# A change to a kernel

A Trainium2 kernel in Tile. Each change is traced through the code before it is run; then its result is given, and at the end why.

## The inputs

From the reference program:

~~~python
D_MODEL = 1024
BATCH = 1
SEQ = 512
DEPTH = 2
GRID_W = 64
Q_BLOCK = 128
ROPE_THETA = 10000.0
EPS = 1e-6
GQA_HEADS = 8
GQA_KV_HEADS = 2
GQA_GROUP = GQA_HEADS // GQA_KV_HEADS
GQA_HEAD_DIM = 64
GQA_WIDTH = GQA_HEADS * GQA_HEAD_DIM
GQA_KV_WIDTH = GQA_KV_HEADS * GQA_HEAD_DIM
MLA_HEADS = 8
MLA_Q_RANK = 256
MLA_KV_RANK = 128
MLA_NOPE_DIM = 64
MLA_ROPE_DIM = 32
MLA_V_DIM = 64
MLA_QK_DIM = MLA_NOPE_DIM + MLA_ROPE_DIM
MLA_WIDTH = MLA_HEADS * MLA_V_DIM
MIX_WIDTH = GQA_WIDTH + MLA_WIDTH
IN_SIZES = (GQA_WIDTH, GQA_KV_WIDTH, GQA_KV_WIDTH, MLA_Q_RANK, MLA_KV_RANK + MLA_ROPE_DIM)
IN_WIDTH = sum(IN_SIZES)
IN_OFFSETS = tuple(int(v) for v in np.cumsum(IN_SIZES)[:-1])
MEM_TOKENS = 256
MEM_HEADS = 4
MEM_HEAD_DIM = 128
MEM_WIDTH = MEM_HEADS * MEM_HEAD_DIM
N_EXPERTS = 16
EXPERT_FF = 512
EC_CAPACITY_FACTOR = 2
kernel_name = "hybrid_gqa_mla_memxattn_ecmoe_encoder"
_drawn_inputs = setup_inputs
def setup_inputs(seed: int = 0) -> dict:
    key = jax.random.key(seed)
    ks = iter(jax.random.split(key, 32))
    L = DEPTH
    def w(shape, fan_in):
        return jax.random.normal(next(ks), shape, jnp.float32) * fan_in ** -0.5
    def gain(shape):
        return 1.0 + 0.02 * jax.random.normal(next(ks), shape, jnp.float32)
    return {
        "x": jax.random.normal(next(ks), (BATCH, SEQ, D_MODEL), jnp.float32),
        "mem": jax.random.normal(next(ks), (BATCH, MEM_TOKENS, D_MODEL), jnp.float32),
        "ln_mix": gain((L, D_MODEL)),
        "w_in": w((L, D_MODEL, IN_WIDTH), D_MODEL),
        "gqa_q_norm": gain((L, GQA_HEAD_DIM)),
        "gqa_k_norm": gain((L, GQA_HEAD_DIM)),
        "mla_q_norm": gain((L, MLA_Q_RANK)),
        "mla_kv_norm": gain((L, MLA_KV_RANK)),
        "w_q_b": w((L, MLA_Q_RANK, MLA_HEADS * MLA_QK_DIM), MLA_Q_RANK),
        "w_kv_b": w((L, MLA_KV_RANK, MLA_HEADS * (MLA_NOPE_DIM + MLA_V_DIM)), MLA_KV_RANK),
        "out_norm_gqa": gain((L, GQA_WIDTH)),
        "out_norm_mla": gain((L, MLA_WIDTH)),
        "w_o": w((L, MIX_WIDTH, D_MODEL), MIX_WIDTH),
        "ln_mem": gain((L, D_MODEL)),
        "ln_mem_kv": gain((L, D_MODEL)),
        "w_mem_q": w((L, D_MODEL, MEM_WIDTH), D_MODEL),
        "w_mem_kv": w((L, D_MODEL, 2 * MEM_WIDTH), D_MODEL),
        "w_mem_o": w((L, MEM_WIDTH, D_MODEL), MEM_WIDTH),
        "ln_ffn": gain((L, D_MODEL)),
        "w_router": w((L, D_MODEL, N_EXPERTS), D_MODEL),
        "w_gate": w((L, N_EXPERTS, D_MODEL, EXPERT_FF), D_MODEL),
        "w_up": w((L, N_EXPERTS, D_MODEL, EXPERT_FF), D_MODEL),
        "w_down": w((L, N_EXPERTS, EXPERT_FF, D_MODEL), EXPERT_FF),
        "ln_final": gain((D_MODEL,)),
    }
def setup_inputs(seed=0):
    import zlib
    import numpy as np
    out = dict(_drawn_inputs(seed))
    spreads = {}
    factors = {'gqa_q_norm': 4.102,
     'gqa_k_norm': 3.811,
     'mla_q_norm': 3.646,
     'out_norm_gqa': 3.047,
     'out_norm_mla': 3.247,
     'ln_mem': 8.0,
     'ln_mem_kv': 8.0,
     'ln_ffn': 3.802,
     'ln_final': 2.922}
    for name, (base, spread) in spreads.items():
        noise = np.random.default_rng([zlib.crc32(name.encode()), seed]).standard_normal(out[name].shape)
        drawn = base * np.exp(spread * noise) if base else spread * noise
        out[name] = __import__('jax').numpy.asarray(drawn.astype(out[name].dtype))
    for name, factor in factors.items():
        out[name] = (out[name] * factor).astype(out[name].dtype)
    return out
~~~

## The kernel

This version passes the check below. Parts that the changes do not touch are left out, as marked.

~~~python
from contextlib import ExitStack
import numpy as np
import concourse.bass as bass
import concourse.tile as tile
from concourse import mybir
from concourse._compat import with_exitstack
F32 = mybir.dt.float32
F32R = mybir.dt.float32r
AF = mybir.ActivationFunctionType
ALU = mybir.AluOpType
AX = mybir.AxisListType
PSUM = bass.MemoryType.PSUM
P = 128
D = 1024
S = 512
L = 2
NB = S // P
ND = D // P
EPS = 1e-6
NE = 16
CAP = 64
FF = 512
EW_KEEP = 1
EW_A = 10
EW_B = 4
P_BUFS = 5
B4 = 10
LA = 4
@with_exitstack
def kernel_body(ctx: ExitStack, tc: tile.TileContext, a: dict, out: bass.AP):
    nc = tc.nc
    const = ctx.enter_context(tc.tile_pool(name="const", bufs=1))
    ew = ctx.enter_context(tc.tile_pool(name="ew", bufs=EW_KEEP))
    ps = ctx.enter_context(tc.tile_pool(name="ps", bufs=8, space=PSUM))
    uid = [0]
    def nm(s):
        uid[0] += 1
        return f"{s}_{uid[0]}"
    def bank():
        return ps.tile([P, 512], F32, tag="ps", name=nm("ps"))
    x = const.tile([P, NB, D], F32, name="x")
    for b in range(NB):
        nc.sync.dma_start(x[:, b, :], a["x"][b * P:(b + 1) * P, :])
    ident = const.tile([P, P], F32, name="ident")
    nc.sync.dma_start(ident, a["ident"])
    gains = const.tile([P, L, 43], F32, name="gains")
    nc.sync.dma_start(gains, a["gains"])
    mhalf = const.tile([P, 16], F32, name="mhalf")
    nc.gpsimd.memset(mhalf, -0.5)
    ones = const.tile([P, 1], F32, name="ones")
    nc.gpsimd.memset(ones, 1.0)
    qkg = const.tile([P, L, 128], F32, name="qkg")
    rope_m = const.tile([P, 2, NB, 32], F32, name="rope_m")
    wr = const.tile([P, L, ND, NE], F32, name="wr")
    iota = const.tile([P, CAP], F32, name="iota")
    ident_r = const.tile([P, P], F32R, name="ident_r")
    def late_constants():
        nc.sync.dma_start(qkg, a["qkg"])
        nc.sync.dma_start(rope_m, a["rope_m"])
        nc.sync.dma_start(wr, a["wr"])
        nc.sync.dma_start(iota, a["iota"])
        nc.vector.tensor_copy(ident_r, ident)
    G_MIX, G_MEM, G_MKV, G_FFN, G_CQ, G_CKV, G_OG, G_OM = 0, 8, 16, 24, 32, 34, 35, 39
    def gain(l, base, i):
        return gains[:, l, base + i:base + i + 1]
    def rstd(pool, ss, n, width, tag="rs"):
        v = pool.tile([P, n], F32, tag=tag + "v", name=nm("var"), bufs=2)
        nc.vector.tensor_scalar(v, ss, 1.0 / width, EPS, op0=ALU.mult, op1=ALU.add)
        r = pool.tile([P, n], F32, tag=tag, name=nm("rstd"), bufs=2)
        nc.gpsimd.tensor_tensor(out=r, in0=v, in1=mhalf[:, :n], op=ALU.pow)
        return r
    def split(dst_hi, dst_lo, src, scale=1.0):
        if isinstance(scale, float) and scale == 1.0:
            nc.scalar.copy(dst_hi, src)
            nc.vector.tensor_tensor(out=dst_lo, in0=src, in1=dst_hi.bitcast(F32), op=ALU.subtract)
        else:
            nc.scalar.activation(dst_hi, src, AF.Copy, scale=scale)
            nc.vector.scalar_tensor_tensor(out=dst_lo, in0=src, scalar=scale, in1=dst_hi.bitcast(F32),
                                           op0=ALU.mult, op1=ALU.subtract)
    class Weights:
        def __init__(self, pool, chunks):
            self.pool, self.chunks, self.made, self.i = pool, chunks, [], 0
        def get(self):
            while len(self.made) < min(self.i + 2, len(self.chunks)):
                src, nk, n = self.chunks[len(self.made)]
                raw = self.pool.tile([P, 2, 512], F32, tag="raw", name=nm("raw"), bufs=3)
                hi = self.pool.tile([P, 2, 512], F32R, tag="whi", name=nm("whi"), bufs=2)
                lo = self.pool.tile([P, 2, 512], F32R, tag="wlo", name=nm("wlo"), bufs=2)
                nc.sync.dma_start(raw[:, :nk, :n], src)
                split(hi[:, :nk, :n], lo[:, :nk, :n], raw[:, :nk, :n])
                self.made.append((hi, lo))
            self.i += 1
            return self.made[self.i - 1]
    def mm3(o, lh, ll, rh, rl, start, stop):
        nc.tensor.matmul(o, lh, rh, start=start, stop=False)
        nc.tensor.matmul(o, ll, rh, start=False, stop=False)
        nc.tensor.matmul(o, lh, rl, start=False, stop=stop)
    def square_sum(ss, src, n):
        j = const.tile([P, 512], mybir.dt.bfloat16, tag="junk", name=nm("junk"), bufs=1)
        nc.scalar.activation(j[:, :n], src, AF.Square, accum_out=ss)
    class Norm:
        def __init__(self, src):
            self.src = src
            self.ss = const.tile([P, NB, 2], F32, tag="nss", name=nm("nss"), bufs=2)
        def half(self, b, n):
            square_sum(self.ss[:, b, n:n + 1], self.src(b)[:, n * 512:(n + 1) * 512], 512)
        def rstd(self, b, r=None):
            v = const.tile([P, 2], F32, tag="nv", name=nm("nv"), bufs=2)
            nc.vector.tensor_scalar(v[:, 0:1], self.ss[:, b, 0:1], 1.0 / D, EPS, op0=ALU.mult, op1=ALU.add)
            nc.vector.scalar_tensor_tensor(out=v[:, 1:2], in0=self.ss[:, b, 1:2], scalar=1.0 / D, in1=v[:, 0:1],
                                           op0=ALU.mult, op1=ALU.add)
            if r is None:
                r = const.tile([P, 1], F32, tag="nr", name=nm("nr"), bufs=4)
            nc.gpsimd.tensor_tensor(out=r, in0=v[:, 1:2], in1=mhalf[:, :1], op=ALU.pow)
            return r
        def apply(self, b, dst):
            nc.vector.tensor_scalar(dst, self.src(b), self.rstd(b), None, op0=ALU.mult)
    def x_norm():
        return Norm(lambda b: x[:, b, :])
    def softmax_exp(pool, s, n, groups=1):
        m = pool.tile([P, groups], F32, tag="smm", name=nm("smm"), bufs=6)
        nc.vector.tensor_reduce(out=m, in_=s.rearrange("p (g n) -> p g n", g=groups), axis=AX.X, op=ALU.max, negate=True)
        p = pool.tile([P, 512], F32, tag="P", name=nm("P"), bufs=P_BUFS)
        z = pool.tile([P, groups], F32, tag="smz", name=nm("smz"), bufs=6)
        for g in range(groups):
            nc.scalar.activation(p[:, g * n:(g + 1) * n], s[:, g * n:(g + 1) * n], AF.Exp,
                                 bias=m[:, g:g + 1], accum_out=z[:, g:g + 1])
        return p, z
    def softmax_div(pool, p, z, n, groups=1):
        rz = pool.tile([P, groups], F32, tag="smr", name=nm("smr"), bufs=6)
        nc.vector.reciprocal(out=rz, in_=z)
        for g in range(groups):
            pg = p[:, g * n:(g + 1) * n]
            nc.vector.tensor_scalar(pg, pg, rz[:, g:g + 1], None, op0=ALU.mult)
    ks2 = [[2 * i, 2 * i + 1] for i in range(4)]
    next_norm = x_norm()
    for b in range(NB):
        for n in range(2):
            next_norm.half(b, n)
    for l in range(L):
        core_s, mix_s = ExitStack(), ExitStack()
        cp = core_s.enter_context(tc.tile_pool(name=f"core{l}", bufs=1, reuse_waits="tile"))
        ap = mix_s.enter_context(tc.tile_pool(name=f"mix{l}", bufs=1, reuse_waits="tile"))
        def b4(shape, dt, n):
            return cp.tile(shape, dt, tag="b4", name=nm(n), bufs=B4)
# ... lines 146 to 154 left out
        W = Weights(cp, chunks)
        def gemm_tok(his, los, ks, n, mid=(), post=()):
            acc = [bank() for _ in range(NB)]
            nk = sum(len(k) for k in ks)
            for ci, kk in enumerate(ks):
# ... lines 160 to 166 left out
                if ci in post:
                    post[ci]()
            return acc
        def transposed(xn, nblk, base, kper):
            his, los = [], []
            for d in range(ND):
                if d % kper == 0:
                    th = b4([P, kper, nblk * P], F32R, "hTh")
                    tl = b4([P, kper, nblk * P], F32R, "hTl")
                pt = bank()
                for b in range(nblk):
                    nc.tensor.transpose(pt[:, b * P:(b + 1) * P], xn(b)[:, d * P:(d + 1) * P], ident)
                split(th[:, d % kper, :], tl[:, d % kper, :], pt[:, :nblk * P], gain(l, base, d))
                his.append(th[:, d % kper, :])
                los.append(tl[:, d % kper, :])
            return his, los
        def x_transposed(norm, base):
            xn = cp.tile([P, NB, D], F32, tag="xn", name=nm("xn"))
            for b in range(NB):
                norm.apply(b, xn[:, b, :])
            return transposed(lambda b: xn[:, b, :], NB, base, 2)
        his, los = x_transposed(next_norm, G_MIX)
        tabs = {}
        def rope_tables():
            if l == 0:
                late_constants()
            rope_g = ap.tile([P, 2, NB, 64], F32, tag="rope", name=nm("rope_g"))
            nc.sync.dma_start(rope_g, a["rope_g"])
            for nme, goff, sc in (("q", 0, 0.125), ("k", 64, 1.0)):
                g1 = ap.tile([P, 64], F32, tag="g1" + nme, name=nm("g1"))
                nc.gpsimd.tensor_scalar(g1, qkg[:, l, goff:goff + 64], sc, None, op0=ALU.mult)
                tcos = ap.tile([P, NB, 64], F32, tag="tc" + nme, name=nm("tc"))
                tsin = ap.tile([P, NB, 64], F32, tag="ts" + nme, name=nm("ts"))
                nc.gpsimd.tensor_tensor(out=tcos, in0=rope_g[:, 0], in1=g1.unsqueeze(1).broadcast_to([P, NB, 64]),
                                        op=ALU.mult)
                for hf in range(2):
                    o = slice(hf * 32, hf * 32 + 32)
                    i = slice(32 - hf * 32, 64 - hf * 32)
                    nc.gpsimd.tensor_tensor(out=tsin[:, :, o], in0=rope_g[:, 1, :, o],
                                            in1=g1[:, i].unsqueeze(1).broadcast_to([P, NB, 32]), op=ALU.mult)
                tabs[nme] = (tcos, tsin)
        qk = ap.tile([P, NB, 640], F32, tag="u12", name=nm("qk"))
        vg = ap.tile([P, NB, 128], F32, tag="vg", name=nm("vg"))
        cq = ap.tile([P, NB, 416], F32, tag="cq", name=nm("cq"))
        def rope_heads(pt, b, h0, nh, tab):
            w = nh * 64
            j = ap.tile([P, 384], F32, tag="rsq", name=nm("rsq"))
            nc.scalar.square(j[:, :w], pt)
            ss = ap.tile([P, 8], F32, tag="rss", name=nm("rss"), bufs=2)
            nc.vector.tensor_reduce(out=ss[:, :nh], in_=j[:, :w].rearrange("p (h d) -> p h d", d=64), axis=AX.X,
                                    op=ALU.add)
            r = rstd(ap, ss[:, :nh], nh, 64, tag=f"rr{nh}")
            tcos, tsin = tab
            pv = pt.rearrange("p (h d) -> p h d", d=64)
            t1 = ap.tile([P, 384], F32, tag="rt1", name=nm("rt1"), bufs=2)
            t1v = t1[:, :w].rearrange("p (h d) -> p h d", d=64)
            nc.vector.tensor_tensor(out=t1v, in0=pv, in1=tcos[:, b:b + 1, :].broadcast_to([P, nh, 64]), op=ALU.mult)
            t2 = ap.tile([P, 384], F32, tag="rt2", name=nm("rt2"), bufs=2)
            t2v = t2[:, :w].rearrange("p (h d) -> p h d", d=64)
            for hf in range(2):
                o = slice(hf * 32, hf * 32 + 32)
                i = slice(32 - hf * 32, 64 - hf * 32)
                nc.vector.tensor_tensor(out=t2v[:, :, o], in0=pv[:, :, i],
                                        in1=tsin[:, b:b + 1, o].broadcast_to([P, nh, 32]), op=ALU.mult)
            nc.gpsimd.tensor_tensor(out=t1[:, :w], in0=t1[:, :w], in1=t2[:, :w], op=ALU.add)
            dst = qk[:, b, h0 * 64:h0 * 64 + w].rearrange("p (h d) -> p h d", d=64)
            nc.vector.tensor_tensor(out=dst, in0=t1v, in1=r.unsqueeze(2).broadcast_to([P, nh, 64]), op=ALU.mult)
        acc_a = gemm_tok(his, los, ks2, 384, post={0: rope_tables})
        acc_b = gemm_tok(his, los, ks2, 384, post={
            b: lambda b=b: rope_heads(acc_a[b][:, 0:384], b, 0, 6, tabs["q"]) for b in range(NB)})
        def evac_b(b):
            rope_heads(acc_b[b][:, 128:256], b, 8, 2, tabs["k"])
            rope_heads(acc_b[b][:, 0:128], b, 6, 2, tabs["q"])
            nc.scalar.copy(vg[:, b, :], acc_b[b][:, 256:384])
        class Unit:
            pass
        def stage_a(u):
            u.p, u.z = softmax_exp(cp, u.pair.score(u.r, u.qb), S)
        def stage_a2(u):
            softmax_div(cp, u.p, u.z, S)
        def stage_b(u):
            if u.w % 4 == 0:
                u.pair.pt = [b4([P, NB, 256], F32, "PT") for _ in range(2)]
            u.pt = u.pair.pt
            pt = bank()
            for tb in range(NB):
                nc.tensor.transpose(pt[:, tb * P:(tb + 1) * P], u.p[:, tb * P:(tb + 1) * P], ident)
            qs = slice(u.qb % 2 * P, u.qb % 2 * P + P)
            nc.scalar.copy(u.pt[u.r][:, :, qs], pt.rearrange("p (t q) -> p t q", t=NB))
# ... lines 256 to 268 left out
        class Group:
            def __init__(self, gbase, norm=None):
                self.gbase, self.norm, self.h, self.l, self.sq = gbase, norm, [], [], None
            def add(self, o):
                t = b4([P, 2, S], F32R, "oT")
                split(t[:, 0, :], t[:, 1, :], o, gain(l, self.gbase, len(self.h)))
                self.h.append(t[:, 0, :])
                self.l.append(t[:, 1, :])
                s2 = ap.tile([P, S], F32, tag="osq", name=nm("osq"), bufs=2)
                nc.scalar.square(s2, o)
                if self.sq is None:
                    self.sq = s2
                else:
                    nc.gpsimd.tensor_tensor(out=self.sq, in0=self.sq, in1=s2, op=ALU.add)
# ... lines 283 to 301 left out
            def pieces(self):
                return [lambda n=n, b=b: self.block(n, b) for n in range(2) for b in range(NB)]
# ... lines 304 to 308 left out
        mem_norm = x_norm()
        grp_m = Group(G_OM, mem_norm)
        def prep_kk():
            kk = ap.tile([P, 2, 2, S], F32R, tag="k8", name=nm("kk"), bufs=2)
            pk = bank()
            for b in range(NB):
                nc.tensor.transpose(pk[:, b * P:(b + 1) * P], qk[:, b, 512:640], ident)
            for h in range(2):
                src = pk[h * 64:h * 64 + 64, :]
                for r in range(2):
                    split(kk[r * 64:r * 64 + 64, h, 0, :], kk[r * 64:r * 64 + 64, h, 1, :], src)
            st["kk"] = kk
        def prep_q(hp):
            pq = bank()
            for b in range(NB):
                nc.tensor.transpose(pq[:, b * P:(b + 1) * P], qk[:, b, hp * P:(hp + 1) * P], ident)
            t = ap.tile([P, 2, S], F32R, tag="qm4", name=nm("qs"), bufs=4)
            for r in range(2):
                split(t[r * 64:r * 64 + 64, r, :], t[64 - r * 64:128 - r * 64, r, :], pq[r * 64:r * 64 + 64, :])
            st["q", hp] = t
        def pair_g(hp):
            pr = Pair()
            t, kk, kvh = st["q", hp], st["kk"], hp // 2
            def score(r, qb):
                s = bank()
                for i in range(2):
                    nc.tensor.matmul(s, t[:, r, qb * P:(qb + 1) * P], kk[:, kvh, i, :], start=i == 0, stop=i == 1)
                return s
            pr.score, pr.v, pr.grp = score, (lambda r, tb: vg[:, tb, kvh * 64:kvh * 64 + 64]), grp_g
            return pr
        def kr_rows():
            km = ap.tile([P, 2, 2, S], F32R, tag="k8", name=nm("km"), bufs=2)
            pt = bank()
            for b in range(NB):
                nc.tensor.transpose(pt[:96, b * P:(b + 1) * P], cq[:, b, 320:416], ident)
            for i in range(2):
                split(km[64:96, i, 0, :], km[64:96, i, 1, :], pt[64:96, :])
            st.setdefault("km", []).append(km)
# ... lines 347 to 362 left out
        def mla_q(g, b):
            if g == 0 and b == 0:
                st["qm"] = ap.tile([P, NB, 8, 96], F32, tag="u12", name=nm("qm"))
# ... lines 366 to 376 left out
            t1 = ap.tile([P, 4, 32], F32, tag="mt1", name=nm("mt1"), bufs=2)
            t2 = ap.tile([P, 4, 32], F32, tag="mt2", name=nm("mt2"), bufs=2)
# ... lines 379 to 385 left out
        def mla_kv():
            wkh = b4([P, 2, 512], F32R, "wk")
            wvh = b4([P, 2, 512], F32R, "wv")
            raw = b4([P, 2, 512], F32, "kvraw")
            nc.sync.dma_start(raw, a["w_kv_b"][l])
            split(wkh[:, 0, :], wkh[:, 1, :], raw[:, 0, :])
            split(wvh[:, 0, :], wvh[:, 1, :], raw[:, 1, :])
            st["wkh"], st["wvh"] = wkh, wvh
            st["vm"] = ap.tile([P, NB, 512], F32, tag="vm", name=nm("vm"))
        def mla_v(b):
            acc = bank()
            bs = slice(b * P, (b + 1) * P)
            ckvT, wvh, vm = st["ckvT"], st["wvh"], st["vm"]
            mm3(acc, ckvT[:, 0, bs], ckvT[:, 1, bs], wvh[:, 0, :], wvh[:, 1, :], True, True)
            nc.scalar.copy(vm[:, b, :], acc)
        def prep_mk(hp):
            km, wkh, ckvT = st["km"][hp % 2], st["wkh"], st["ckvT"]
            pk = bank()
            hs = slice(hp * P, hp * P + P)
            mm3(pk, wkh[:, 0, hs], wkh[:, 1, hs], ckvT[:, 0, :], ckvT[:, 1, :], True, True)
            for i in range(2):
                split(km[0:64, i, 0, :], km[0:64, i, 1, :], pk[i * 64:i * 64 + 64, :])
        def prep_mq(h):
            qm = st["qm"]
            pq = bank()
            for b in range(NB):
                nc.tensor.transpose(pq[:96, b * P:(b + 1) * P], qm[:, b, h, :], ident)
            t = ap.tile([P, 2, S], F32R, tag="qm4", name=nm("qmT"), bufs=4)
            split(t[:96, 0, :], t[:96, 1, :], pq[:96, :], msc)
            st["qm", h] = t
        def pair_m(hp):
            pr = Pair()
            ts = [st["qm", 2 * hp + r] for r in range(2)]
            km, vm = st["km"][hp % 2], st["vm"]
            def score(r, qb):
                s = bank()
                bs = slice(qb * P, (qb + 1) * P)
                mm3(s, ts[r][:96, 0, bs], ts[r][:96, 1, bs], km[:96, r, 0, :], km[:96, r, 1, :], True, True)
                return s
            pr.score, pr.grp = score, grp_m
            pr.v = lambda r, tb: vm[:, tb, (2 * hp + r) * 64:(2 * hp + r) * 64 + 64]
            return pr
        hooks = {}
        def at(i, f):
            hooks.setdefault(i, []).append(f)
# ... lines 431 to 448 left out
        def mem_prelude():
            mn = [b4([P, D], F32, "mn") for _ in range(2)]
            norm = Norm(lambda b: mn[b])
            for b in range(2):
                nc.sync.dma_start(mn[b], a["mem"][:, b, :])
            for b in range(2):
                for n in range(2):
                    norm.half(b, n)
                norm.apply(b, mn[b])
            mem_in["n"] = mn
        class Stream:
            def __init__(self, makers, hooks):
                self.makers, self.hooks, self.units, self.t = makers, hooks, [], 0
                self.n = 8 * len(makers)
# ... lines 463 to 481 left out
            def finish(self):
                last = max(self.n + LA, max(self.hooks))
                while self.t <= last:
                    self.step()
        stream = Stream([lambda hp=hp: pair_g(hp) for hp in range(4)] + [lambda hp=hp: pair_m(hp) for hp in range(4)],
                        hooks)
        acc = gemm_tok(his, los, ks2, 416, mid={3: stream.step},
                       post={0: lambda: (evac_b(0), evac_b(1)), 1: lambda: (evac_b(2), evac_b(3))})
        css = ap.tile([P, 2, NB], F32, tag="css", name=nm("css"))
        for b in range(NB):
            nc.scalar.copy(cq[:, b, :], acc[b][:, 0:416])
            square_sum(css[:, 0, b:b + 1], acc[b][:, 0:256], 256)
            square_sum(css[:, 1, b:b + 1], acc[b][:, 256:384], 128)
        def mla_norm():
            rq = rstd(ap, css[:, 0, :], NB, 256, tag="rcq")
            rkv = rstd(ap, css[:, 1, :], NB, 128, tag="rckv")
            kt1 = ap.tile([P, NB, 32], F32, tag="kt1", name=nm("kt1"))
            kt2 = ap.tile([P, NB, 32], F32, tag="kt2", name=nm("kt2"))
            kr = cq[:, :, 384:416]
            nc.gpsimd.tensor_tensor(out=kt1, in0=kr, in1=rope_m[:, 0], op=ALU.mult)
            nc.gpsimd.tensor_tensor(out=kt2[:, :, 0:16], in0=kr[:, :, 16:32], in1=rope_m[:, 1, :, 0:16], op=ALU.mult)
            nc.gpsimd.tensor_tensor(out=kt2[:, :, 16:32], in0=kr[:, :, 0:16], in1=rope_m[:, 1, :, 16:32], op=ALU.mult)
            nc.gpsimd.tensor_tensor(out=kr, in0=kt1, in1=kt2, op=ALU.add)
            for b in range(NB):
                nc.vector.tensor_scalar(cq[:, b, 0:256], cq[:, b, 0:256], rq[:, b:b + 1], None, op0=ALU.mult)
                nc.vector.tensor_scalar(cq[:, b, 256:384], cq[:, b, 256:384], rkv[:, b:b + 1], None, op0=ALU.mult)
        hooks[8] = [mla_norm]
        at(62, mem_prelude)
# ... lines 510 to 517 left out
        acc = [bank() for _ in range(4)]
        for i in range(4):
            wh, wl = W.get()
            for h in range(4):
                for j in range(2):
                    k = 2 * i + j
                    hs = slice(h * P, (h + 1) * P)
                    mm3(acc[h][:, :256], wh[:, j, hs], wl[:, j, hs], mh[k], ml[k], k == 0, k == 7)
        for h in range(4):
            nc.scalar.copy(kT[:, h, :], acc[h][:, :256])
        acc = [bank() for _ in range(2)]
        for i in range(4):
            wh, wl = W.get()
            for m in range(2):
                for j in range(2):
                    k = 2 * i + j
                    ms = slice(m * P, (m + 1) * P)
                    mm3(acc[m], mh[k][:, ms], ml[k][:, ms], wh[:, j, :], wl[:, j, :], k == 0, k == 7)
        for m in range(2):
            nc.scalar.copy(vv[:, m, :], acc[m])
        his, los = x_transposed(mem_norm, G_MEM)
        acc = [bank() for _ in range(4)]
        for i in range(4):
            wh, wl = W.get()
            for h in range(4):
                for j in range(2):
                    k = 2 * i + j
                    hs = slice(h * P, (h + 1) * P)
                    mm3(acc[h], wh[:, j, hs], wl[:, j, hs], his[k], los[k], k == 0, k == 7)
        qT = []
        for h in range(4):
            if h % 2 == 0:
                t = b4([P, 2, S], F32, "qT")
            nc.scalar.activation(t[:, h % 2, :], acc[h], AF.Copy, scale=float(128 ** -0.5))
            qT.append(t[:, h % 2, :])
        oh, ol = [], []
        units = [(hp, qb) for hp in range(2) for qb in range(NB)]
        probs = {}
        pts = {}
        la = 4
        for i in range(len(units) + la):
            if i < len(units):
                hp, qb = units[i]
                s = bank()
                bs = slice(qb * P, (qb + 1) * P)
                for r in range(2):
                    nc.tensor.matmul(s[:, r * 256:r * 256 + 256], qT[2 * hp + r][:, bs], kT[:, 2 * hp + r, :],
                                     start=True, stop=True)
                probs[i] = softmax_exp(cp, s, 256, groups=2)
            if 0 <= i - 1 < len(units):
                softmax_div(cp, *probs[i - 1], 256, groups=2)
            if i - la < 0:
                continue
            hp, qb = units[i - la]
            if qb == 0:
                pts = [b4([P, 2, S], F32, "PTm") for _ in range(2)]
            p, _ = probs.pop(i - la)
            bs = slice(qb * P, (qb + 1) * P)
            pt = bank()
            for j in range(4):
                nc.tensor.transpose(pt[:, j * P:(j + 1) * P], p[:, j * P:(j + 1) * P], ident)
            nc.scalar.copy(pts[0][:, :, bs], pt[:, 0:256].rearrange("p (m q) -> p m q", m=2))
            nc.vector.tensor_copy(pts[1][:, :, bs], pt[:, 256:512].rearrange("p (m q) -> p m q", m=2))
            if qb == NB - 1:
                for r in range(2):
                    o = bank()
                    for m in range(2):
                        nc.tensor.matmul(o, vv[:, m, (2 * hp + r) * P:(2 * hp + r + 1) * P], pts[r][:, m, :],
                                         start=m == 0, stop=m == 1)
                    t = b4([P, 2, S], F32R, "oTm")
                    split(t[:, 0, :], t[:, 1, :], o)
                    oh.append(t[:, 0, :])
                    ol.append(t[:, 1, :])
        ffn_norm = x_norm()
        rs = const.tile([P, NB], F32, tag="frs", name=nm("frs"))
        wrg = cp.tile([P, ND, NE], F32, tag="wrg", name=nm("wrg"))
        nc.gpsimd.tensor_tensor(out=wrg, in0=wr[:, l],
                                in1=gains[:, l, G_FFN:G_FFN + 8].unsqueeze(2).broadcast_to([P, ND, NE]), op=ALU.mult)
        plg = bank()
        wo = {}
        def out_block(n, b):
            if b == 0:
                wo[n] = [W.get() for _ in range(2)]
            acc = bank()
            bs = slice(b * P, (b + 1) * P)
            for k in range(4):
                wh, wl = wo[n][k // 2]
                mm3(acc, oh[k][:, bs], ol[k][:, bs], wh[:, k % 2, :], wl[:, k % 2, :], k == 0, k == 3)
            xs = x[:, b, n * 512:(n + 1) * 512]
            nc.vector.tensor_tensor(out=xs, in0=acc, in1=xs, op=ALU.add)
            ffn_norm.half(b, n)
            if n == 1:
                ffn_norm.rstd(b, rs[:, b:b + 1])
        def router(b):
            xn = b4([P, D], F32, "xnr")
            nc.vector.tensor_scalar(xn, x[:, b, :], rs[:, b:b + 1], None, op0=ALU.mult)
            ht = b4([P, ND, P], F32, "rht")
            for hf in range(2):
                pt = bank()
                for i in range(4):
                    d = hf * 4 + i
                    nc.tensor.transpose(pt[:, i * P:(i + 1) * P], xn[:, d * P:(d + 1) * P], ident)
                src = pt.rearrange("p (d t) -> p d t", d=4)
                if hf == 0:
                    nc.scalar.copy(ht[:, 0:4, :], src)
                else:
                    nc.vector.tensor_copy(ht[:, 4:8, :], src)
            for d in range(ND):
                nc.tensor.matmul(plg[:, b * NE:(b + 1) * NE], ht[:, d, :], wrg[:, d, :], start=d == 0, stop=d == ND - 1)
        for n in range(2):
            for b in range(NB):
# ... lines 629 to 635 left out
        mp = moe.enter_context(tc.tile_pool(name=f"moe{l}", bufs=1, reuse_waits="tile"))
        ewa = moe.enter_context(tc.tile_pool(name=f"ewa{l}", bufs=EW_A, side="right", reuse_waits="tile"))
        xh = mp.tile([P, NB, D], F32R, name=nm("xh"))
        xl = mp.tile([P, NB, D], F32R, name=nm("xl"))
        aff = mp.tile([P, NB, NE], F32, name=nm("aff"))
        pos = mp.tile([P, 4, NB, 4], F32, name=nm("pos"))
        rt = ExitStack()
        rp = rt.enter_context(tc.tile_pool(name=f"rt{l}", bufs=1, reuse_waits="tile"))
        for b in range(NB):
            nc.scalar.activation(xh[:, b, :], x[:, b, :], AF.Copy, scale=rs[:, b:b + 1])
            t = rp.tile([P, D], F32, tag="xt", name=nm("xt"), bufs=2)
            nc.gpsimd.tensor_scalar(t, x[:, b, :], rs[:, b:b + 1], None, op0=ALU.mult)
            nc.gpsimd.tensor_tensor(out=xl[:, b, :], in0=t, in1=xh[:, b, :].bitcast(F32), op=ALU.subtract)
        lg = plg[:, 0:NB * NE].rearrange("p (b e) -> p b e", e=NE)
        mxl = rp.tile([P, NB], F32, name=nm("mxl"))
        nc.vector.tensor_reduce(out=mxl, in_=lg, axis=AX.X, op=ALU.max)
        nc.vector.tensor_tensor(out=aff, in0=lg, in1=mxl.unsqueeze(2).broadcast_to([P, NB, NE]), op=ALU.subtract)
        nc.scalar.activation(aff, aff, AF.Exp)
        zl = rp.tile([P, NB], F32, name=nm("zl"))
        nc.vector.tensor_reduce(out=zl, in_=aff, axis=AX.X, op=ALU.add)
        rzl = rp.tile([P, NB], F32, name=nm("rzl"))
        nc.vector.reciprocal(out=rzl, in_=zl)
        nc.vector.tensor_tensor(out=aff, in0=aff, in1=rzl.unsqueeze(2).broadcast_to([P, NB, NE]), op=ALU.mult)
        pT = bank()
        for b in range(NB):
            nc.tensor.transpose(pT[:NE, b * P:(b + 1) * P], aff[:, b, :], ident)
        wk = rp.tile([NE, S], F32, name=nm("wk"))
        m8 = rp.tile([NE, CAP], F32, name=nm("m8"))
        for i in range(CAP // 8):
            src = wk if i else pT[:NE, :]
            nc.vector.max(out=m8[:, 8 * i:8 * i + 8], in_=src)
            nc.vector.match_replace(out=wk, in_to_replace=m8[:, 8 * i:8 * i + 8], in_values=src, imm_value=-1.0)
        mk = wk
        nc.vector.tensor_scalar(mk, wk, -0.5, None, op0=ALU.is_le)
        cs = rp.tile([NE, S], F32, name=nm("cs"))
        nc.vector.tensor_tensor_scan(out=cs, data0=ones[:NE, :].broadcast_to([NE, S]), data1=mk, initial=0.0,
                                     op0=ALU.mult, op1=ALU.add)
        nc.vector.tensor_tensor(out=cs, in0=cs, in1=mk, op=ALU.mult)
        pp = bank()
        for b in range(NB):
# ... lines 676 to 678 left out
        ewb = moe.enter_context(tc.tile_pool(name=f"ewb{l}", bufs=EW_B, reuse_waits="tile"))
        slots = [ew] * EW_KEEP + [ewa] * EW_A + [ewb] * EW_B
        seq = [0]
        def chunk(e, c):
            t = slots[seq[0] % len(slots)].tile([P, 2048], F32, tag="ew", name=nm("ew"))
            seq[0] += 1
            nc.sync.dma_start(t, a["moe"][l, e, c])
            return t
        next_norm = x_norm()
        class Experts:
            pass
        def gather(g):
            oh = mp.tile([P, NB, 256], F32R, tag="oh", name=nm("oh"), bufs=1)
# ... lines 692 to 696 left out
            for i, e in enumerate(prs):
                e.p = 2 * g + i
                e.xg = mp.tile([P, ND, P], F32, tag="xg", name=nm("xg"), bufs=3)
            def fill(d):
                pg = bank()
                for b in range(NB):
                    nc.tensor.matmul(pg[:, :256], xh[:, b, d * P:(d + 1) * P], oh[:, b, :], start=b == 0, stop=False)
                    nc.tensor.matmul(pg[:, :256], xl[:, b, d * P:(d + 1) * P], oh[:, b, :], start=False,
                                     stop=b == NB - 1)
                for i, e in enumerate(prs):
                    nc.scalar.activation(e.xg[:, d, :], pg[:, i * P:i * P + P], AF.Copy, scale=gain(l, G_FFN, d))
            for i, e in enumerate(prs):
                e.oh = oh[:, :, i * P:i * P + P]
                e.fill = [lambda d=d: fill(d) for d in range(ND)] if i == 0 else []
            return prs
        def select(e):
            pS = bank()
            pSr = pS.bitcast(F32R)
            for b in range(NB):
                nc.tensor.transpose(pSr[:, b * P:(b + 1) * P], e.oh[:, b, :], ident_r)
            e.sel = mp.tile([P, S], F32R, tag="sel", name=nm("sel"), bufs=2)
            nc.scalar.copy(e.sel, pS)
            pgt = bank()
            for b in range(NB):
                nc.tensor.matmul(pgt[:, 0:2], e.oh[:, b, :].bitcast(F32), aff[:, b, 2 * e.p:2 * e.p + 2],
                                 start=b == 0, stop=b == NB - 1)
            e.gt = mp.tile([P, 1], F32, tag="gt", name=nm("gt"), bufs=2)
            nc.vector.tensor_copy(e.gt[0:64, :], pgt[0:64, 0:1])
            nc.vector.tensor_copy(e.gt[64:128, :], pgt[64:128, 1:2])
        def up_half(e, acc, w, kc):
            ch = [chunk(2 * e.p + i, w * 2 + kc) for i in range(2)]
            for j in range(4):
                k = kc * 4 + j
                while e.fill and len(e.fill) > ND - 3 - k:
                    e.fill.pop(0)()
                for i in range(2):
                    nc.tensor.matmul(acc[i * 64:i * 64 + 64, :], e.xg[:, k, i * 64:i * 64 + 64],
                                     ch[i][:, j * 512:(j + 1) * 512], start=k == 0, stop=k == 7)
        def hid_t(e):
            pH = bank()
            for f in range(4):
                nc.tensor.transpose(pH[:, f * P:(f + 1) * P], e.hid[:, f * P:(f + 1) * P], ident)
            e.hT = mp.tile([P, 4, P], F32, tag="hT", name=nm("hT"), bufs=1)
            nc.scalar.copy(e.hT, pH.rearrange("p (f s) -> p f s", f=4))
        def down(e):
# ... lines 742 to 752 left out
            for n in range(2):
                th = mp.tile([P, 512], F32R, tag="yh", name=nm("yh"), bufs=2)
                tl = mp.tile([P, 512], F32R, tag="yl", name=nm("yl"), bufs=2)
                split(th, tl, py[n])
                e.y.append((th, tl))
        def scatter(e):
            for n in range(2):
                ns = slice(n * 512, n * 512 + 512)
                for b in range(NB):
                    o = bank()
                    sl = e.sel[:, b * P:(b + 1) * P]
                    for i in range(2):
                        nc.tensor.matmul(o, sl, e.y[n][i], start=i == 0, stop=i == 1)
                    nc.vector.tensor_tensor(out=x[:, b, ns], in0=o, in1=x[:, b, ns], op=ALU.add)
                    if e.p == NE // 2 - 1:
                        next_norm.half(b, n)
        prev = None
        for g in range(4):
            for e in gather(g):
                ag = bank()
                up_half(e, ag, 0, 0)
                if prev is not None:
                    hid_t(prev)
                up_half(e, ag, 0, 1)
                if prev is not None:
                    down(prev)
                select(e)
                au = bank()
                up_half(e, au, 1, 0)
                if prev is not None:
                    scatter(prev)
                up_half(e, au, 1, 1)
                sg = mp.tile([P, FF], F32, tag="sg", name=nm("sg"), bufs=1)
                nc.scalar.activation(sg, ag, AF.Silu)
                nc.vector.scalar_tensor_tensor(out=sg, in0=au, scalar=e.gt, in1=sg, op0=ALU.mult, op1=ALU.mult)
                e.hid = sg
                prev = e
        hid_t(prev)
# ... lines 791 to 793 left out
    fp = ctx.enter_context(tc.tile_pool(name="fin", bufs=1))
    lnf = fp.tile([P, D], F32, name="lnf")
    nc.sync.dma_start(lnf, a["lnf"])
    for b in range(NB):
        r = next_norm.rstd(b)
        o = fp.tile([P, D], F32, tag="fo", name=nm("fo"), bufs=4)
        nc.vector.scalar_tensor_tensor(out=o, in0=x[:, b, :], scalar=r, in1=lnf, op0=ALU.mult, op1=ALU.mult)
        nc.sync.dma_start(out[b * P:(b + 1) * P, :], o)
def _rope_tables(rot):
    axis = rot // 2
    row = np.repeat(np.arange(S // 64, dtype=np.float32), 64)
    col = np.tile(np.arange(64, dtype=np.float32), S // 64)
    inv = np.float32(10000.0) ** (-np.arange(0, axis, 2, dtype=np.float32) / np.float32(axis))
    ang = np.concatenate([row[:, None] * inv[None, :], col[:, None] * inv[None, :]], axis=-1).astype(np.float32)
    c, s = np.cos(ang), np.sin(ang)
    t = np.stack([np.concatenate([c, c], -1), np.concatenate([-s, s], -1)])
    return np.ascontiguousarray(t.reshape(2, NB, P, rot).transpose(2, 0, 1, 3)).astype(np.float32)
def _layout(i):
    def kchunk(w, nk):
        l, k, n = w.shape
        return np.ascontiguousarray(w.reshape(l, k // (P * nk), nk, P, n).transpose(0, 1, 3, 2, 4))
    def cols(g):
        return g.reshape(L, -1, P)
# ... lines 817 to 852 left out
def kernel(**inputs):
    import concourse.bacc as bacc
    from concourse.bass_utils import run_bass_kernel_spmd
    arrays = _layout({k: np.asarray(v) for k, v in inputs.items()})
    nc = bacc.Bacc("TRN2", target_bir_lowering=False, num_devices=1)
    aps = {k: nc.dram_tensor(k, v.shape, mybir.dt.from_np(v.dtype), kind="ExternalInput").ap()
           for k, v in arrays.items()}
    out = nc.dram_tensor("out", (S, D), F32, kind="ExternalOutput").ap()
    with tile.TileContext(nc) as tc:
        kernel_body(tc, aps, out)
    r = run_bass_kernel_spmd(nc, [arrays], core_ids=[0])
    return r.results[0]["out"].reshape(1, S, D)
~~~

## The check

Each version is built for the chip and then run in the instruction-level simulator with its race detector on. The run must end, and the outputs must be finite and agree with the reference within bounds. A version can fail by a data race, a semaphore race, a deadlock, NaN or inf, wrong values, a read of memory that it has not written, or a refusal by the build. The simulator fills memory that was never written with NaN and refuses most reads of bytes that still belong to an earlier tile. Tile gives a tile its slot at its first write; tiles of one tag take their slots in the order in which the code first writes them, while other ready work may be reordered; a deadlock over slots is found when the kernel is built. The race detector takes semaphore waits and drains, with what follows from them, as order. Queue order serves between TensorE's matmuls and transposes, except in the row-tile case below; on another engine it does not order a compute instruction's write after an earlier compute instruction's read, whatever the distance. It also counts as data races, when nothing orders them, two engines on one PSUM bank and 32-partition quadrant, reads included; two matmuls from different row tiles of one tiling mode into one bank and quadrant; and two Pool instructions in which different Q7 cores both read or both write the same 16 partitions, the cores being counted from each operand's start partition. A wait on an engine's compute instruction covers its earlier compute instructions. Most reads of SBUF or PSUM bytes last written under another tensor's name are refused, padding included.

## Change 1, to the kernel above

~~~diff
--- before.py
+++ after.py
@@ -63,9 +63,9 @@
     G_MIX, G_MEM, G_MKV, G_FFN, G_CQ, G_CKV, G_OG, G_OM = 0, 8, 16, 24, 32, 34, 35, 39
     def gain(l, base, i):
         return gains[:, l, base + i:base + i + 1]
-    def rstd(pool, ss, n, width, tag="rs"):
+    def rstd(pool, ss, n, width, tag="rs", eps=EPS):
         v = pool.tile([P, n], F32, tag=tag + "v", name=nm("var"), bufs=2)
-        nc.vector.tensor_scalar(v, ss, 1.0 / width, EPS, op0=ALU.mult, op1=ALU.add)
+        nc.vector.tensor_scalar(v, ss, 1.0 / width, eps, op0=ALU.mult, op1=ALU.add)
         r = pool.tile([P, n], F32, tag=tag, name=nm("rstd"), bufs=2)
         nc.gpsimd.tensor_tensor(out=r, in0=v, in1=mhalf[:, :n], op=ALU.pow)
         return r
@@ -95,36 +95,38 @@
         nc.tensor.matmul(o, lh, rh, start=start, stop=False)
         nc.tensor.matmul(o, ll, rh, start=False, stop=False)
         nc.tensor.matmul(o, lh, rl, start=False, stop=stop)
-    def square_sum(ss, src, n):
+    def square_sum(ss, src, n, scale=1.0):
         j = const.tile([P, 512], mybir.dt.bfloat16, tag="junk", name=nm("junk"), bufs=1)
-        nc.scalar.activation(j[:, :n], src, AF.Square, accum_out=ss)
+        nc.scalar.activation(j[:, :n], src, AF.Square, scale=scale, accum_out=ss)
     class Norm:
         def __init__(self, src):
             self.src = src
             self.ss = const.tile([P, NB, 2], F32, tag="nss", name=nm("nss"), bufs=2)
         def half(self, b, n):
             square_sum(self.ss[:, b, n:n + 1], self.src(b)[:, n * 512:(n + 1) * 512], 512)
-        def rstd(self, b, r=None):
-            v = const.tile([P, 2], F32, tag="nv", name=nm("nv"), bufs=2)
-            nc.vector.tensor_scalar(v[:, 0:1], self.ss[:, b, 0:1], 1.0 / D, EPS, op0=ALU.mult, op1=ALU.add)
-            nc.vector.scalar_tensor_tensor(out=v[:, 1:2], in0=self.ss[:, b, 1:2], scalar=1.0 / D, in1=v[:, 0:1],
-                                           op0=ALU.mult, op1=ALU.add)
-            if r is None:
-                r = const.tile([P, 1], F32, tag="nr", name=nm("nr"), bufs=4)
-            nc.gpsimd.tensor_tensor(out=r, in0=v[:, 1:2], in1=mhalf[:, :1], op=ALU.pow)
-            return r
+            self.v = const.tile([P, NB], F32, tag="nv", name=nm("nv"), bufs=2)
+            self.r = const.tile([P, NB], F32, tag="nr", name=nm("nr"), bufs=2)
+        def rstd(self, b):
+            ss, v = self.ss[:, b, :], self.v[:, b:b + 1]
+            nc.vector.tensor_scalar(v, ss[:, 0:1], 1.0 / D, EPS, op0=ALU.mult, op1=ALU.add)
+            nc.vector.scalar_tensor_tensor(out=v, in0=ss[:, 1:2], scalar=1.0 / D, in1=v, op0=ALU.mult, op1=ALU.add)
+            nc.gpsimd.tensor_tensor(out=self.r[:, b:b + 1], in0=v, in1=mhalf[:, :1], op=ALU.pow)
+            return self.r[:, b:b + 1]
         def apply(self, b, dst):
             nc.vector.tensor_scalar(dst, self.src(b), self.rstd(b), None, op0=ALU.mult)
     def x_norm():
         return Norm(lambda b: x[:, b, :])
-    def softmax_exp(pool, s, n, groups=1):
+    def softmax_exp(pool, s, n, groups=1, scale=None):
         m = pool.tile([P, groups], F32, tag="smm", name=nm("smm"), bufs=6)
         nc.vector.tensor_reduce(out=m, in_=s.rearrange("p (g n) -> p g n", g=groups), axis=AX.X, op=ALU.max, negate=True)
+        if scale is not None:
+            nc.vector.tensor_scalar(m, m, scale, None, op0=ALU.mult)
         p = pool.tile([P, 512], F32, tag="P", name=nm("P"), bufs=P_BUFS)
         z = pool.tile([P, groups], F32, tag="smz", name=nm("smz"), bufs=6)
         for g in range(groups):
             nc.scalar.activation(p[:, g * n:(g + 1) * n], s[:, g * n:(g + 1) * n], AF.Exp,
-                                 bias=m[:, g:g + 1], accum_out=z[:, g:g + 1])
+                                 bias=m[:, g:g + 1], scale=1.0 if scale is None else scale,
+                                 accum_out=z[:, g:g + 1])
         return p, z
     def softmax_div(pool, p, z, n, groups=1):
         rz = pool.tile([P, groups], F32, tag="smr", name=nm("smr"), bufs=6)
@@ -180,12 +182,13 @@
                 his.append(th[:, d % kper, :])
                 los.append(tl[:, d % kper, :])
             return his, los
-        def x_transposed(norm, base):
-            xn = cp.tile([P, NB, D], F32, tag="xn", name=nm("xn"))
-            for b in range(NB):
-                norm.apply(b, xn[:, b, :])
-            return transposed(lambda b: xn[:, b, :], NB, base, 2)
-        his, los = x_transposed(next_norm, G_MIX)
+        def x_transposed(base):
+            return transposed(lambda b: x[:, b, :], NB, base, 2)
+        his, los = x_transposed(G_MIX)
+        mix_norm, ev = next_norm, ap.tile([P, NB], F32, tag="ev", name=nm("ev"))
+        for b in range(NB):
+            mix_norm.rstd(b)
+        nc.vector.tensor_scalar(ev, mix_norm.v, EPS, None, op0=ALU.mult)
         tabs = {}
         def rope_tables():
             if l == 0:
@@ -215,7 +218,7 @@
             ss = ap.tile([P, 8], F32, tag="rss", name=nm("rss"), bufs=2)
             nc.vector.tensor_reduce(out=ss[:, :nh], in_=j[:, :w].rearrange("p (h d) -> p h d", d=64), axis=AX.X,
                                     op=ALU.add)
-            r = rstd(ap, ss[:, :nh], nh, 64, tag=f"rr{nh}")
+            r = rstd(ap, ss[:, :nh], nh, 64, tag=f"rr{nh}", eps=ev[:, b:b + 1])
             tcos, tsin = tab
             pv = pt.rearrange("p (h d) -> p h d", d=64)
             t1 = ap.tile([P, 384], F32, tag="rt1", name=nm("rt1"), bufs=2)
@@ -237,7 +240,7 @@
         def evac_b(b):
             rope_heads(acc_b[b][:, 128:256], b, 8, 2, tabs["k"])
             rope_heads(acc_b[b][:, 0:128], b, 6, 2, tabs["q"])
-            nc.scalar.copy(vg[:, b, :], acc_b[b][:, 256:384])
+            nc.scalar.activation(vg[:, b, :], acc_b[b][:, 256:384], AF.Copy, scale=mix_norm.r[:, b:b + 1])
         class Unit:
             pass
         def stage_a(u):
@@ -489,9 +492,10 @@
                        post={0: lambda: (evac_b(0), evac_b(1)), 1: lambda: (evac_b(2), evac_b(3))})
         css = ap.tile([P, 2, NB], F32, tag="css", name=nm("css"))
         for b in range(NB):
-            nc.scalar.copy(cq[:, b, :], acc[b][:, 0:416])
-            square_sum(css[:, 0, b:b + 1], acc[b][:, 0:256], 256)
-            square_sum(css[:, 1, b:b + 1], acc[b][:, 256:384], 128)
+            r = mix_norm.r[:, b:b + 1]
+            nc.scalar.activation(cq[:, b, :], acc[b][:, 0:416], AF.Copy, scale=r)
+            square_sum(css[:, 0, b:b + 1], acc[b][:, 0:256], 256, r)
+            square_sum(css[:, 1, b:b + 1], acc[b][:, 256:384], 128, r)
         def mla_norm():
             rq = rstd(ap, css[:, 0, :], NB, 256, tag="rcq")
             rkv = rstd(ap, css[:, 1, :], NB, 128, tag="rckv")
@@ -535,7 +539,9 @@
                     mm3(acc[m], mh[k][:, ms], ml[k][:, ms], wh[:, j, :], wl[:, j, :], k == 0, k == 7)
         for m in range(2):
             nc.scalar.copy(vv[:, m, :], acc[m])
-        his, los = x_transposed(mem_norm, G_MEM)
+        his, los = x_transposed(G_MEM)
+        for b in range(NB):
+            mem_norm.rstd(b)
         acc = [bank() for _ in range(4)]
         for i in range(4):
             wh, wl = W.get()
@@ -563,7 +569,7 @@
                 for r in range(2):
                     nc.tensor.matmul(s[:, r * 256:r * 256 + 256], qT[2 * hp + r][:, bs], kT[:, 2 * hp + r, :],
                                      start=True, stop=True)
-                probs[i] = softmax_exp(cp, s, 256, groups=2)
+                probs[i] = softmax_exp(cp, s, 256, groups=2, scale=mem_norm.r[:, qb:qb + 1])
             if 0 <= i - 1 < len(units):
                 softmax_div(cp, *probs[i - 1], 256, groups=2)
             if i - la < 0:
@@ -589,7 +595,6 @@
                     oh.append(t[:, 0, :])
                     ol.append(t[:, 1, :])
         ffn_norm = x_norm()
-        rs = const.tile([P, NB], F32, tag="frs", name=nm("frs"))
         wrg = cp.tile([P, ND, NE], F32, tag="wrg", name=nm("wrg"))
         nc.gpsimd.tensor_tensor(out=wrg, in0=wr[:, l],
                                 in1=gains[:, l, G_FFN:G_FFN + 8].unsqueeze(2).broadcast_to([P, ND, NE]), op=ALU.mult)
@@ -607,16 +612,14 @@
             nc.vector.tensor_tensor(out=xs, in0=acc, in1=xs, op=ALU.add)
             ffn_norm.half(b, n)
             if n == 1:
-                ffn_norm.rstd(b, rs[:, b:b + 1])
+                ffn_norm.rstd(b)
         def router(b):
-            xn = b4([P, D], F32, "xnr")
-            nc.vector.tensor_scalar(xn, x[:, b, :], rs[:, b:b + 1], None, op0=ALU.mult)
             ht = b4([P, ND, P], F32, "rht")
             for hf in range(2):
                 pt = bank()
                 for i in range(4):
                     d = hf * 4 + i
-                    nc.tensor.transpose(pt[:, i * P:(i + 1) * P], xn[:, d * P:(d + 1) * P], ident)
+                    nc.tensor.transpose(pt[:, i * P:(i + 1) * P], x[:, b, d * P:(d + 1) * P], ident)
                 src = pt.rearrange("p (d t) -> p d t", d=4)
                 if hf == 0:
                     nc.scalar.copy(ht[:, 0:4, :], src)
@@ -638,15 +641,16 @@
         xh = mp.tile([P, NB, D], F32R, name=nm("xh"))
         xl = mp.tile([P, NB, D], F32R, name=nm("xl"))
         aff = mp.tile([P, NB, NE], F32, name=nm("aff"))
+        affr = mp.tile([P, NB, NE, 2], F32, name=nm("affr"))
         pos = mp.tile([P, 4, NB, 4], F32, name=nm("pos"))
         rt = ExitStack()
         rp = rt.enter_context(tc.tile_pool(name=f"rt{l}", bufs=1, reuse_waits="tile"))
         for b in range(NB):
-            nc.scalar.activation(xh[:, b, :], x[:, b, :], AF.Copy, scale=rs[:, b:b + 1])
-            t = rp.tile([P, D], F32, tag="xt", name=nm("xt"), bufs=2)
-            nc.gpsimd.tensor_scalar(t, x[:, b, :], rs[:, b:b + 1], None, op0=ALU.mult)
-            nc.gpsimd.tensor_tensor(out=xl[:, b, :], in0=t, in1=xh[:, b, :].bitcast(F32), op=ALU.subtract)
-        lg = plg[:, 0:NB * NE].rearrange("p (b e) -> p b e", e=NE)
+            nc.scalar.copy(xh[:, b, :], x[:, b, :])
+            nc.gpsimd.tensor_tensor(out=xl[:, b, :], in0=x[:, b, :], in1=xh[:, b, :].bitcast(F32), op=ALU.subtract)
+        rsb = ffn_norm.r.unsqueeze(2).broadcast_to([P, NB, NE])
+        lg = rp.tile([P, NB, NE], F32, name=nm("lg"))
+        nc.vector.tensor_tensor(out=lg, in0=plg[:, 0:NB * NE].rearrange("p (b e) -> p b e", e=NE), in1=rsb, op=ALU.mult)
         mxl = rp.tile([P, NB], F32, name=nm("mxl"))
         nc.vector.tensor_reduce(out=mxl, in_=lg, axis=AX.X, op=ALU.max)
         nc.vector.tensor_tensor(out=aff, in0=lg, in1=mxl.unsqueeze(2).broadcast_to([P, NB, NE]), op=ALU.subtract)
@@ -659,6 +663,8 @@
         pT = bank()
         for b in range(NB):
             nc.tensor.transpose(pT[:NE, b * P:(b + 1) * P], aff[:, b, :], ident)
+        nc.gpsimd.tensor_tensor(out=affr[:, :, :, 0], in0=aff, in1=rsb, op=ALU.mult)
+        nc.gpsimd.tensor_copy(affr[:, :, :, 1], rsb)
         wk = rp.tile([NE, S], F32, name=nm("wk"))
         m8 = rp.tile([NE, CAP], F32, name=nm("m8"))
         for i in range(CAP // 8):
@@ -718,11 +724,12 @@
             nc.scalar.copy(e.sel, pS)
             pgt = bank()
             for b in range(NB):
-                nc.tensor.matmul(pgt[:, 0:2], e.oh[:, b, :].bitcast(F32), aff[:, b, 2 * e.p:2 * e.p + 2],
+                nc.tensor.matmul(pgt[:, 0:4], e.oh[:, b, :].bitcast(F32),
+                                 affr[:, b, 2 * e.p:2 * e.p + 2, :].rearrange("p e c -> p (e c)"),
                                  start=b == 0, stop=b == NB - 1)
-            e.gt = mp.tile([P, 1], F32, tag="gt", name=nm("gt"), bufs=2)
-            nc.vector.tensor_copy(e.gt[0:64, :], pgt[0:64, 0:1])
-            nc.vector.tensor_copy(e.gt[64:128, :], pgt[64:128, 1:2])
+            e.gt = mp.tile([P, 2], F32, tag="gt", name=nm("gt"), bufs=2)
+            nc.vector.tensor_copy(e.gt[0:64, :], pgt[0:64, 0:2])
+            nc.vector.tensor_copy(e.gt[64:128, :], pgt[64:128, 2:4])
         def up_half(e, acc, w, kc):
             ch = [chunk(2 * e.p + i, w * 2 + kc) for i in range(2)]
             for j in range(4):
@@ -783,8 +790,8 @@
                     scatter(prev)
                 up_half(e, au, 1, 1)
                 sg = mp.tile([P, FF], F32, tag="sg", name=nm("sg"), bufs=1)
-                nc.scalar.activation(sg, ag, AF.Silu)
-                nc.vector.scalar_tensor_tensor(out=sg, in0=au, scalar=e.gt, in1=sg, op0=ALU.mult, op1=ALU.mult)
+                nc.scalar.activation(sg, ag, AF.Silu, scale=e.gt[:, 1:2])
+                nc.vector.scalar_tensor_tensor(out=sg, in0=au, scalar=e.gt[:, 0:1], in1=sg, op0=ALU.mult, op1=ALU.mult)
                 e.hid = sg
                 prev = e
         hid_t(prev)
~~~

### Trace

1. The diff in order.
- `rstd` gains `eps`, and `square_sum` gains `scale`.
- `Norm` owns `v` and `r`, both [P,4], tags "nv" and "nr", two slots each.
- `softmax_exp` gains `scale`.
- `x_transposed` drops tile "xn" and transposes `x` itself. `ev` [P,4] is new in `ap`.
- `rope_heads`, `evac_b` and the `cq`/`css` loop take the row factor late.
- The memory attention scales logits by `mem_norm.r`.
- `frs` and "xnr" go, and the router transposes `x`.
- `xh`/`xl` hold raw `x`, "xt" goes, `lg` becomes an SBUF tile, and `affr` [P,4,16,2] is new.
- `pgt` widens to four columns, `e.gt` to two, and Silu takes a scale.

2. Norm slots. Does a third live `Norm` starve "nv" or "nr"? First writes per layer run: mix at the layer top, the prelude norm at hook 62, `mem_norm` after its transposes, `ffn_norm` in `out_block`, then the next layer's mix.
- Mix takes slot 0; its `r` is last read by the `css` loop, written before `at(62, mem_prelude)` can be stepped to its turn after that hook is registered.
- Prelude takes slot 1 and is read only by its two `apply` calls.
- `mem_norm` takes slot 0 after mix; its last read is the eighth `softmax_exp`.
- `ffn_norm` takes slot 1 after prelude; its last reads are `lg` and the two `affr` writes.
- The next mix takes slot 0 after `mem_norm`, and layer 1 repeats it; the final norm takes slot 0.
Every release precedes the write that needs it, so no slot cycle forms. "nss" keeps its size and writing order.

3. Are unwritten columns read? `ev` reads all of `mix_norm.v`, after `for b in range(NB): mix_norm.rstd(b)` fills columns 0..3. `rsb` reads all of `ffn_norm.r`, filled by `out_block(1, b)` for b = 0..3. The prelude writes columns 0 and 1 and reads only those. `mem_norm.r[:, qb]` is filled for four blocks before the unit loop. Closed.

4. GQA arithmetic. Raw projections are q' = q·sqrt(v), with v the mean square plus EPS. `rstd` forms mean(q'²) + EPS·v = v(mean(q²)+EPS), and its -0.5 power cancels sqrt(v) exactly. This holds for 6, 2 and 2 heads, with `ev[:, b:b+1]` matching token block b. V has no such norm, and gets `scale=mix_norm.r[:, b:b + 1]` in `evac_b`. Both match the old product up to rounding.
Is an immediate first scalar with a pointer second scalar legal? The Trainium skill's page on DVE scalar operands describes fp32 immediates and [P,1] pointer scalars, and constrains dtypes only when both are pointers. `ev` is F32, so no clash arises.

5. MLA. `cq` is copied with scale r, so the 416 columns, including the rope part, hold normalised values. `square_sum(..., r)` squares r·in, so `css` equals the former sums and EPS stays unscaled. ScalarE computes func(scale·in+bias) with a per-partition scale, as the Trainium skill's ScalarE page states. The operand is SBUF F32 and the source PSUM; both are legal.

6. Memory attention. `qT` holds q'·128^-0.5 with queries on the partitions of `s`. Row maxima are negated, then `tensor_scalar(m, m, scale)` gives -r·max, and Exp computes r·s' - r·max. r is positive, so the maximum survives; groups 0 and 1 share the query row, hence the same r. Unit 0 uses qb 0, unit 5 qb 1, unit 7 qb 3. The in-place scaling follows the reduce on VectorE and precedes ScalarE's read; Tile records these edges. For ordinary attention `scale` is None and 1.0 is used.

7. Direct transposes of `x`. Could a later update overtake them? `x` is one tracked tile; the first transposes precede the output pieces and the second follow them, where `apply` formerly read the same `x`. The additions in `out_block` come later in program order, so they wait on the reads. The splits keep hi plus residual at any scale. Lines of `block` and `step` are left out; the diff does not touch them.

8. Router. `plg` holds logits divided by r; `lg` multiplies back with `rsb`, one PSUM input and one SBUF input to VectorE. Softmax then proceeds as formerly. `xh + xl` is raw `x`; the GpSimd subtraction reads SBUF only, before scatter changes `x`. Removing "xnr" lowers demand on tag "b4".

9. `affr`. Component 0 is aff·r and component 1 is r, both by GpSimd with SBUF operands from partition 0, so the cores own the same partitions in both. Together they fill all 128 floats per partition. Lifetimes: `affr` lies in `mp`, which outlives `rp`. For pair p, `affr[:, b, 2p:2p+2, :]` is four contiguous floats: p=0 columns 0..3, p=7 experts 14 and 15. Slots 0..63 take `pgt` 0:2 and slots 64..127 take 2:4, which matches the expert halves, so `e.gt` is wholly written.

10. Expert arithmetic. `xg` is x·gain, so `ag` and `au` lack r per slot row. Silu gets scale `e.gt[:, 1:2]` = r, and `au` is multiplied by `e.gt[:, 0:1]` = aff·r. The product is the former aff·up·silu(gate). `select(e)` writes `gt` before Silu in program order, and two slots cover consecutive pairs. `gather` is partly left out, yet the printed fill and stationary slices fix the layout.

11. Space in the MoE phase, bytes per partition with 32-byte rounding.
- const: 16384+512+352+64+32+3072+256+512+1024+192 = 22400.
- Weight slots: 15×8192 = 122880.
- mp: `xh`,`xl` 32768; `aff` 256; `affr` 512; `pos` 256; oh 4096; xg 12288; sel 4096; gt 64; hT 2048; sg 2048; yh and yl 8192: 66624.
The total is 211904 against about 208 KiB, leaving about 900. The earlier version comes to 211488: `affr` adds 512, while two "nr" slots and `frs` return 96. Unprinted `gather` or `down` tiles could alter this, but nothing printed goes over. In the routing phase, dropping "xt" saves 8192 while `lg` adds 256; the core phase loses 16384 of "xn".

12. PSUM and neighbours. New readers of accumulators wait on `ev`, `r` or `e.gt`, none of which comes from a bank those readers hold; no wait cycle forms. No two-SBUF-input VectorE operation has differing start quadrants.

13. Weighing. No fault follows from the printed code. The riskiest access is Silu's per-slot scale from `pgt`, closed by the copies of `pgt[0:64, 0:2]` and `pgt[64:128, 2:4]`; the thin SBUF margin is the remaining doubt. The forecast is that the version passes.

Verdict before the run: it passes the check (chance of passing: 86 in 100).

### Result

The version read memory that it had not written, or went out of bounds.

~~~text
RuntimeError: Attempt to read data for sbuf tensor nr_980_3710 (id: 690) accessed memory that's potentially conflicting with
  - nr_795_2861 (line 108, id: 570)
  - nr_969_3647 (line 108, id: 683)
~~~

## Trying a fix

The message refuses a read under the name nr_980_3710 because bytes there belong to nr_795_2861 and nr_969_3647. All are "nr" tiles of line 108. That line and the `self.v` line stand in `half`, after `square_sum`, not in `__init__` as step 2 assumed. So every `half` call replaces both tiles. `out_block(1, b)` calls `half`, then `rstd(b)`, which writes only column b of a new `r`. After block 3, `rsb` reads all four columns of the last `r`; only column 3 was written in it. Columns 0 to 2 likely hold leftovers, nr_969's from block 1. A repair can give one `Norm` one `v` and one `r` for all blocks. Making them in `__init__` does so for every norm; the other norms read only columns already written.

~~~diff
--- before.py
+++ after.py
@@ -103,8 +103,8 @@
             self.src = src
             self.ss = const.tile([P, NB, 2], F32, tag="nss", name=nm("nss"), bufs=2)
+            self.v = const.tile([P, NB], F32, tag="nv", name=nm("nv"), bufs=2)
+            self.r = const.tile([P, NB], F32, tag="nr", name=nm("nr"), bufs=2)
         def half(self, b, n):
             square_sum(self.ss[:, b, n:n + 1], self.src(b)[:, n * 512:(n + 1) * 512], 512)
-            self.v = const.tile([P, NB], F32, tag="nv", name=nm("nv"), bufs=2)
-            self.r = const.tile([P, NB], F32, tag="nr", name=nm("nr"), bufs=2)
         def rstd(self, b):
             ss, v = self.ss[:, b, :], self.v[:, b:b + 1]
~~~

The four `rstd` calls of `ffn_norm` now fill one `v` and one `r`, so `rsb` reads only bytes written under that name. Sizes and slot counts stay. The first writes run mix, prelude, memory, FFN, next mix; with two slots each reuse follows the last read of the tile two earlier. The remaining risk is a fault after `lg` that the stopped run had not reached, or expert selection changed by rounding of the scaled logits. Both look small. Chance of passing: 88 in 100.

The patched version passed the check.

The run confirms that one `v` and one `r` per `Norm` cure the refused read; the patched version was not run on a chip. It keeps the whole change, adds no slots and gives up no printed part of it. The attribution of nr_969 to block 1 leans on left-out lines 629 to 635. That the other norms of the patched version read only written columns follows from the printed code, since `half` no longer makes tiles. No other printed place needs mending.

## Why change 1 failed

The rule that decides the case is the check's: most reads of SBUF or PSUM bytes last written under another tensor's name are refused. A tile rebound to a new allocation is another tensor, even where it gets the same slot, so columns gathered for one read must be written through one tile. Before the change, `rs` was allocated once, ahead of `out_block`, and took all four factors.

A chip would be harmed too, by the code: with alternating slots, columns 0 and 2 would scale the logits and `affr` with stale factors (not run).

The trace in hindsight. Step 3 went wrong: "`rsb` reads all of `ffn_norm.r`, filled by `out_block(1, b)` for b = 0..3." It assumed one `r` tile per `Norm`. Step 1 had already written "`Norm` owns `v` and `r`", without noting where the allocations stand. Running `out_block(1, 0)` and `out_block(1, 1)` by hand would have shown two tiles with one column written in each.

Step 2's slot list fails for the same reason. The prelude writes two "nr" tiles, since `half` precedes `norm.apply(b, mn[b])` for each b, and `ffn_norm` writes four. With alternating slots, step 9's claim that component 0 of `affr` is aff·r and component 1 is r holds only for blocks 1 and 3. Step 8's claim that `lg` multiplies r back, so that softmax proceeds as formerly, and step 10's that `e.gt` carries r fail in the same way for tokens of blocks 0 and 2. Step 13's "No fault follows from the printed code" is therefore false, and the read by `rsb` was riskier than the Silu scale it names.

Step 3 was right on `mix_norm.v`, whose `half` calls all come before the first `rstd`. The byte sums in step 11 recount correctly, and the patched version leaves them as they are.

To carry over. When per-block results move into a tile held on an object, check which method allocates it and how often that method runs between the column writes and the read of the whole tile.
